# Second RMSNorm of the odd token tiles moved to DMA transposes, with the output projection's loop reordered and norm work spread over its last columns

A Trainium2 kernel in raw Bass for eight cores, reviewed for correctness before it was run.

## The reference

~~~python
import jax, jax.numpy as jnp
from jax import lax
import numpy as np
D_MODEL = 2048
BATCH = 8
SEQ = 2048
DEPTH = 1
HEAD_DIM = 64
N_Q_HEADS = D_MODEL // HEAD_DIM
N_KV_HEADS = 4
GQA_GROUP = N_Q_HEADS // N_KV_HEADS
WINDOW = 128
GLA_HEADS = 4
GLA_DK = (D_MODEL // 2) // GLA_HEADS
GLA_DV = D_MODEL // GLA_HEADS
GLA_GATE_RANK = 16
GLA_GATE_NORMALIZER = 16.0
GLA_CHUNK = 64
FFN_HIDDEN = ((8 * D_MODEL // 3 + 255) // 256) * 256
RMS_EPS = 1e-6
MASK_VALUE = -1e30
IN_WIDTHS = (
    N_Q_HEADS * HEAD_DIM,
    N_KV_HEADS * HEAD_DIM,
    N_KV_HEADS * HEAD_DIM,
    GLA_HEADS * GLA_DK,
    GLA_HEADS * GLA_DK,
    GLA_HEADS * GLA_DV,
    GLA_GATE_RANK,
    GLA_HEADS * GLA_DV,
    D_MODEL,
    D_MODEL,
)
D_IN = sum(IN_WIDTHS)
kernel_name = "hybrid_swa_sink_gla_swiglu_block"
def _rmsnorm(x, w):
    xf = x.astype(jnp.float32)
    y = xf * lax.rsqrt(jnp.mean(xf * xf, axis=-1, keepdims=True) + RMS_EPS)
    return (y * w.astype(jnp.float32)).astype(x.dtype)
def _split_offsets():
    offs, acc = [], 0
    for w in IN_WIDTHS[:-1]:
        acc += w
        offs.append(acc)
    return offs
def _swa_sink_attention(q, k, v, sinks):
    B, T = q.shape[0], q.shape[1]
    nb = T // WINDOW
    qb = q.reshape(B, nb, WINDOW, N_KV_HEADS, GQA_GROUP, HEAD_DIM)
    kb = k.reshape(B, nb, WINDOW, N_KV_HEADS, HEAD_DIM)
    vb = v.reshape(B, nb, WINDOW, N_KV_HEADS, HEAD_DIM)
    k_prev = jnp.concatenate([jnp.zeros_like(kb[:, :1]), kb[:, :-1]], axis=1)
    v_prev = jnp.concatenate([jnp.zeros_like(vb[:, :1]), vb[:, :-1]], axis=1)
    kk = jnp.concatenate([k_prev, kb], axis=2)
    vv = jnp.concatenate([v_prev, vb], axis=2)
    s = jnp.einsum('bnqhgd,bnkhd->bhgnqk', qb, kk).astype(jnp.float32) * (HEAD_DIM ** -0.5)
    qi = jnp.arange(WINDOW)[:, None]
    ki = jnp.arange(2 * WINDOW)[None, :]
    rel = qi + WINDOW - ki
    band = (rel >= 0) & (rel < WINDOW)
    blk = jnp.arange(nb)[:, None, None]
    mask = band[None] & ((blk > 0) | (ki[None] >= WINDOW))
    s = jnp.where(mask, s, MASK_VALUE)
    sink = sinks.astype(jnp.float32).reshape(N_KV_HEADS, GQA_GROUP)[None, :, :, None, None, None]
    sink = jnp.broadcast_to(sink, s.shape[:-1] + (1,))
    p = jax.nn.softmax(jnp.concatenate([s, sink], axis=-1), axis=-1)[..., :-1]
    o = jnp.einsum('bhgnqk,bnkhd->bnqhgd', p.astype(vv.dtype), vv)
    return o.reshape(B, T, N_Q_HEADS * HEAD_DIM)
def _gla(q, k, v, log_a):
    B, T = q.shape[0], q.shape[1]
    nc = T // GLA_CHUNK
    def chunk(t, d):
        return t.astype(jnp.float32).reshape(B, nc, GLA_CHUNK, GLA_HEADS, d).transpose(0, 3, 1, 2, 4)
    qc = chunk(q, GLA_DK) * (GLA_DK ** -0.5)
    kc = chunk(k, GLA_DK)
    vc = chunk(v, GLA_DV)
    g = jnp.cumsum(chunk(log_a, GLA_DK), axis=3)
    g_last = g[..., -1:, :]
    q_dec = qc * jnp.exp(g)
    k_inv = kc * jnp.exp(-g)
    k_to_end = kc * jnp.exp(g_last - g)
    causal = jnp.tril(jnp.ones((GLA_CHUNK, GLA_CHUNK), dtype=bool))
    att = jnp.where(causal, jnp.einsum('bhnid,bhnjd->bhnij', q_dec, k_inv), 0.0)
    o_intra = jnp.einsum('bhnij,bhnjv->bhniv', att, vc)
    upd = jnp.einsum('bhnjd,bhnjv->bhndv', k_to_end, vc)
    decay = jnp.exp(g_last[..., 0, :])
    def step(state, inp):
        d_c, u_c = inp
        return d_c[..., None] * state + u_c, state
    s0 = jnp.zeros((B, GLA_HEADS, GLA_DK, GLA_DV), jnp.float32)
    _, s_prev = lax.scan(step, s0, (jnp.moveaxis(decay, 2, 0), jnp.moveaxis(upd, 2, 0)))
    s_prev = jnp.moveaxis(s_prev, 0, 2)
    o_inter = jnp.einsum('bhnid,bhndv->bhniv', q_dec, s_prev)
    o = o_intra + o_inter
    return o.transpose(0, 2, 3, 1, 4).reshape(B, T, GLA_HEADS, GLA_DV)
def setup_inputs(seed: int = 0) -> dict:
    key = jax.random.key(seed)
    ks = jax.random.split(key, 14)
    f32 = jnp.float32
    def normal(k, shape, scale):
        return jax.random.normal(k, shape, f32) * scale
    return {
        "x": jax.random.normal(ks[0], (BATCH, SEQ, D_MODEL), f32),
        "norm1_w": 1.0 + normal(ks[1], (DEPTH, D_MODEL), 0.02),
        "w_in": normal(ks[2], (DEPTH, D_MODEL, D_IN), D_MODEL ** -0.5),
        "gla_gate_w2": normal(ks[3], (DEPTH, GLA_GATE_RANK, GLA_HEADS * GLA_DK), GLA_GATE_RANK ** -0.5),
        "gla_gate_b": normal(ks[4], (DEPTH, GLA_HEADS * GLA_DK), 0.02),
        "attn_sinks": normal(ks[5], (DEPTH, N_Q_HEADS), 0.5),
        "gla_norm_w": 1.0 + normal(ks[6], (DEPTH, GLA_DV), 0.02),
        "w_out": normal(ks[7], (DEPTH, D_MODEL, D_MODEL), D_MODEL ** -0.5),
        "norm2_w": 1.0 + normal(ks[8], (DEPTH, D_MODEL), 0.02),
        "w_ffn_gate": normal(ks[9], (DEPTH, D_MODEL, FFN_HIDDEN), D_MODEL ** -0.5),
        "w_ffn_up": normal(ks[10], (DEPTH, D_MODEL, FFN_HIDDEN), D_MODEL ** -0.5),
        "w_ffn_down": normal(ks[11], (DEPTH, FFN_HIDDEN, D_MODEL), FFN_HIDDEN ** -0.5),
        "final_norm_w": 1.0 + normal(ks[12], (D_MODEL,), 0.02),
    }
def reference(x, norm1_w, w_in, gla_gate_w2, gla_gate_b, attn_sinks, gla_norm_w, w_out,
              norm2_w, w_ffn_gate, w_ffn_up, w_ffn_down, final_norm_w):
    B, T, _ = x.shape
    offs = _split_offsets()
    h = x
    for l in range(DEPTH):
        u = _rmsnorm(h, norm1_w[l])
        proj = u @ w_in[l]
        aq, ak, av, gq, gk, gv, g_lr, g_r, gate_a, gate_b = jnp.split(proj, offs, axis=-1)
        attn_o = _swa_sink_attention(aq, ak, av, attn_sinks[l])
        gate_logit = (g_lr @ gla_gate_w2[l] + gla_gate_b[l]).astype(jnp.float32)
        log_a = jax.nn.log_sigmoid(gate_logit) / GLA_GATE_NORMALIZER
        gla_o = _gla(gq.reshape(B, T, GLA_HEADS, GLA_DK),
                     gk.reshape(B, T, GLA_HEADS, GLA_DK),
                     gv.reshape(B, T, GLA_HEADS, GLA_DV),
                     log_a.reshape(B, T, GLA_HEADS, GLA_DK))
        gla_o = _rmsnorm(gla_o, gla_norm_w[l]).astype(x.dtype)
        gla_o = gla_o.reshape(B, T, GLA_HEADS * GLA_DV) * jax.nn.silu(g_r)
        merged = jax.nn.sigmoid(gate_a) * attn_o + jax.nn.sigmoid(gate_b) * gla_o
        h = h + merged @ w_out[l]
        v2 = _rmsnorm(h, norm2_w[l])
        ff = jax.nn.silu(v2 @ w_ffn_gate[l]) * (v2 @ w_ffn_up[l])
        h = h + ff @ w_ffn_down[l]
    return _rmsnorm(h, final_norm_w)
~~~

## The kernel before

This version passed the check below.

Parts that the change does not touch are left out, as marked.

~~~python
import numpy as np
import concourse.bass as bass
import concourse.mybir as mybir
from collections import deque
from concourse.bass_utils import run_bass_kernel_spmd
F32 = mybir.dt.float32
BF16 = mybir.dt.bfloat16
AF = mybir.ActivationFunctionType
ALU = mybir.AluOpType
D = 2048
T = 2048
HT = 1024
NTL = HT // 128
KC = D // 128
FF = 5632
HC = FF // 128
DIN = 12816
O_AQ, O_AK, O_AV, O_GQ, O_GK, O_GV, O_GLR, O_GR, O_GA, O_GB = (
    0, 2048, 2304, 2560, 3584, 4608, 6656, 6672, 8720, 10768)
EPS = 1e-6
NEG = -30000.0
KB = 1024
CELL = 256
RING = 4
PIECES = (15, 15, 14)
FIRST = ([((O_AV, 256), (O_GLR, 16)), KC * 272], [((O_AK, 256),), KC * 256], [((O_AQ, 512),), KC * 512],
         [((O_GA, 512),), KC * 512])
ENGS = ("pe", "act", "dve", "pool", "sp")
class Op:
    __slots__ = ("eng", "fn", "deps", "chan", "inc", "signal", "count", "is_dma", "seq")
class Sched:
    def __init__(self, nc):
# ... lines 33 to 37 left out
        self.final_waits = []
    def op(self, eng, fn, reads=(), writes=(), dma=False, chan=None):
        o = Op()
        o.eng = eng
# ... lines 42 to 83 left out
    def emit(self):
        nc = self.nc
        for e in ENGS:
            for o in self.streams[e]:
                for d in o.deps:
                    d.signal = True
        for eng, ops in self.final_waits:
            for d in ops:
                d.signal = True
        sems = {}
        nsem = 0
        for chan, ops in self.chan_ops.items():
            c = 0
            any_sig = False
            for o in ops:
                if o.signal:
                    c += o.inc
                    o.count = c
                    any_sig = True
            if any_sig:
                sems[chan] = nc.alloc_semaphore(name="sm%d" % nsem)
                nsem += 1
        finals = {}
        for eng, ops in self.final_waits:
            finals.setdefault(eng, []).extend(ops)
        handles = {"pe": "tensor", "act": "scalar", "dve": "vector", "pool": "gpsimd", "sp": "sync"}
        with nc.Block() as block:
            for e in ENGS:
# ... lines 112 to 115 left out
                def body(engine, stream=stream, fin=fin):
                    known = {}
                    for o in stream:
                        for d in o.deps:
                            if known.get(d.chan, 0) >= d.count:
                                continue
                            engine.wait_ge(sems[d.chan], d.count)
                            known[d.chan] = d.count
                        ins = o.fn(engine)
                        if o.signal:
                            ins.then_inc(sems[o.chan], o.inc)
                    for d in fin:
                        if known.get(d.chan, 0) >= d.count:
                            continue
                        engine.wait_ge(sems[d.chan], d.count)
                        known[d.chan] = d.count
                block_fn = {"pe": block.tensor, "act": block.scalar, "dve": block.vector, "pool": block.gpsimd,
                            "sp": block.sync}[e]
                block_fn(body)
class Buf:
# ... lines 136 to 169 left out
def build_nc():
    nc = bass.Bass("TRN2", target_bir_lowering=False)
    S = Sched(nc)
    def din(name, shape):
        return nc.dram_tensor(name, list(shape), F32, kind="ExternalInput").ap()
# ... lines 175 to 190 left out
    out = nc.dram_tensor("out", [T, D], F32, kind="ExternalOutput").ap()
    hd = nc.dram_tensor("hd", [T, D], F32, kind="Internal").ap()
    w2d = nc.dram_tensor("w2d", [96, 1024], BF16, kind="Internal").ap()
    sd = nc.dram_tensor("sd", [4, 128, 1024], F32, kind="Internal").ap()
# ... lines 195 to 199 left out
    TOTAL = 212736
# ... lines 201 to 214 left out
    identb = alloc("identb", [128], BF16)
    nw = alloc("nw", [2, KC], F32, at=256)
    sink = alloc("sink", [32], F32, at=384)
    pconst = alloc("pconst", [2], F32, at=512)
# ... lines 219 to 229 left out
    X = alloc("X", [KC, HT], BF16)
    mT = alloc("mT", [KC, HT], BF16)
    M0 = cur[0]
    MSZ = TOTAL - M0
# ... lines 234 to 239 left out
    kT = [alloc("kT", [HT], BF16, at=M0 + o_ * KB) for o_ in (44, 46, 36, 38)]
    vT = alloc("vT", [NTL, 256], BF16, at=c + 8 * KB)
    a_sel = alloc("a_sel", [8, 128], F32, at=c + 12 * KB)
    a_P = [alloc("a_P", [8, 128], BF16, at=c + o_ * KB) for o_ in (16, 18, 68)]
# ... lines 244 to 275 left out
    hboff = [48, 52, 32, 36, 40, 44, 24, 28]
    hb = [alloc("hb", [D], BF16, at=M0 + o_ * KB) for o_ in hboff]
    hsl = [alloc("hsl", [512], F32, at=W0 + 2 * KB * j) for j in range(4)]
    hw = [alloc("hw", [512], F32, at=W0 + 2 * KB * j) for j in range(8)]
# ... lines 280 to 283 left out
    ps = [nc.alloc_psum_tensor("ps%d" % i, [128, 512], F32) for i in range(3)]
    psS = nc.alloc_psum_tensor("psS", [128, 4, 512], F32)
    ps += [psS[:, i, :] for i in range(4)]
    ps.append(nc.alloc_psum_tensor("ps7", [128, 512], F32))
# ... lines 288 to 302 left out
    WQ = {"issued": 0, "used": 0}
    def wkeys(slot, part, nparts):
        return [("w", slot, q) for q in range(4) if q % nparts == part]
    def issue_load():
# ... lines 307 to 311 left out
        for p, (dst_fn, src) in enumerate(parts):
            S.op("pool", (lambda e, dst_fn=dst_fn, src=src, slot=slot: e.dma_start(out=dst_fn(wsl[slot]), in_=src)),
                 writes=wkeys(slot, p, len(parts)), dma=True, chan=("w", slot, p))
        WQ["issued"] = i + 1
    def take():
        i = WQ["used"]
        WQ["used"] = i + 1
# ... lines 319 to 330 left out
    def act(out_ap, in_ap, func, reads, writes, **kw):
        S.op("act", lambda e: e.activation(out=out_ap, in_=in_ap, func=func, **kw), reads=reads, writes=writes)
    def tt(eng, out_ap, a, b, op, reads, writes):
        S.op(eng, lambda e: e.tensor_tensor(out=out_ap, in0=a, in1=b, op=op), reads=reads, writes=writes)
    def stt(out_ap, a, sc, b, op0, op1, reads, writes):
# ... lines 336 to 349 left out
    def memset(eng, ap, v, writes):
        S.op(eng, lambda e: e.memset(ap, v), writes=writes)
    def spdma(out_ap, in_ap, reads, writes, chan):
        return S.op("sp", lambda e: e.dma_start(out=out_ap, in_=in_ap), reads=reads, writes=writes, dma=True, chan=chan)
    def rstd_pool(ss_ap, ss_k, n, f=1.0):
        t_ap, t_k = scol()
        ts("pool", t_ap, ss_ap, f / n, f * EPS, ALU.mult, ALU.add, ss_k, t_k)
        r_ap, r_k = scol()
        tt("pool", r_ap, t_ap, pconst.ap[:, 0:1], ALU.pow, t_k + ["pconst"], r_k)
        return r_ap, r_k
    chain_q = deque()
    side_q = deque()
    def step(q):
        while q:
# ... lines 364 to 366 left out
            except StopIteration:
                q.popleft()
    par = []
    def tick():
        step(chain_q)
        step(side_q)
        for gen in list(par):
            try:
                next(gen)
            except StopIteration:
                par.remove(gen)
    def drain_par():
        while par:
            for gen in list(par):
                try:
                    next(gen)
                except StopIteration:
                    par.remove(gen)
    def spaced(gen):
        for _ in gen:
            yield
            yield
    def sleep(n):
        for _ in range(n):
            yield
# ... lines 392 to 397 left out
    act(ssb.ap[:, 0:1], pconst.ap[:, 0:1], AF.Square, ["pconst"], [("ss", 0, 0)])
    S.op("sp", lambda e: e.dma_start(out=nw.ap[:, 0, :], in_=n1), writes=["nw"], dma=True, chan="c0")
    S.op("sp", lambda e: e.dma_start(out=cst_tmp.ap, in_=cst), writes=cst_tmp.all, dma=True, chan="c2")
    S.op("sp", lambda e: e.dma_start(out=nw.ap[:, 1, :], in_=n2), writes=["nw2"], dma=True, chan="c1")
    S.op("sp", lambda e: e.dma_start(out=sink.ap, in_=sink_l), writes=["sink"], dma=True, chan="c3")
    copy("dve", identb.ap, cst_tmp.ap[:, 0, :], cst_tmp.all, ["identb"])
    copy("dve", tri.ap, cst_tmp.ap[:, 1, :], cst_tmp.all, ["tri"])
    copy("dve", trip.ap, cst_tmp.ap[:, 2, :], cst_tmp.all, ["trip"])
    copy("dve", triq.ap, cst_tmp.ap[:, 3, :], cst_tmp.all, ["triq"])
    S.op("sp", lambda e: e.dma_start(out=gbias.ap, in_=gb_d), writes=["gbias"], dma=True, chan="c4")
    S.op("sp", lambda e: e.dma_start(out=w2m.ap, in_=w2m_d), writes=["w2m"], dma=True, chan="c5")
    for half in range(2):
        f0 = 0
# ... lines 411 to 434 left out
    XTB = [sum([xk(t) for t in range(tb * 4, tb * 4 + 4)], []) for tb in range(2)]
    def transposes(src, src_k, t, nwi, qs=(0, 1, 2, 3)):
        for q in qs:
# ... lines 438 to 445 left out
            S.op("pe", tr, reads=src_k + ["identb"], writes=[("ps", b)])
            sc = nw.ap[:, nwi, q * 4:(q + 1) * 4].unsqueeze(2).to_broadcast([128, 4, 128])
            tt("dve", X.ap[:, q * 4:(q + 1) * 4, t * 128:(t + 1) * 128], tv, sc, ALU.mult,
               [("ps", b), "nw", "nw2"], X.k(q * 4, q * 4 + 4, t * 128, (t + 1) * 128))
    def norm1_load(half, t, buf):
        r0 = half * HT + t * 128
        S.op("pool", lambda e: e.dma_start(out=buf.ap, in_=x[r0:r0 + 128, :]), writes=buf.all, dma=True,
             chan=("xn", buf.off))
    def norm1_tile(half, t, buf):
        ss, ssk = scol()
# ... lines 456 to 459 left out
        yield
        ts("dve", buf.ap, buf.ap, r, None, ALU.mult, None, buf.all + rk, buf.all)
        yield
        transposes(buf.ap, buf.all, t, 0)
# ... lines 464 to 488 left out
    def w2_split():
# ... lines 490 to 494 left out
        copy("dve", p[0], w[0], wt[0].all, wp[0].all)
        tt("dve", w[1], w[0], p[0], ALU.subtract, wt[0].all + wp[0].all, wt[1].all)
        yield
        copy("dve", p[1], w[1], wt[1].all, wp[1].all)
        tt("dve", w[0], w[1], p[1], ALU.subtract, wt[1].all + wp[1].all, wt[0].all)
        yield
        copy("dve", p[2], w[0], wt[0].all, wp[2].all)
        o = w2S.ap[0:96, :]
        ts("dve", o, p[0], w2m.ap[0:96, 0:1], None, ALU.mult, None, wp[0].all + ["w2m"], w2S.all)
        yield
        for j in (1, 2):
            stt(o, p[j], w2m.ap[0:96, j:j + 1], o, ALU.mult, ALU.add, wp[j].all + ["w2m"] + w2S.all, w2S.all)
        spdma(w2d, o, w2S.all, ["w2d"], "w2d")
        yield
    def v_group(t, vslot):
        def evv(b):
# ... lines 511 to 514 left out
            copy("act", vT.ap[:, t, :], ps[b][:, 0:256], [("ps", b)], vT.k(t, t + 1))
            copy("pool", st_.ap[:, 0:48].rearrange("p (a b) -> p a b", a=3), z.unsqueeze(1).to_broadcast([128, 3, 16]),
                 zk, st_.all)
            tt("pool", r1, z, st_.ap[:, 0:16], ALU.subtract, zk + st_.all, rk)
            copy("pool", st_.ap[:, 48:80].rearrange("p (a b) -> p a b", a=2), r1.unsqueeze(1).to_broadcast([128, 2, 16]),
                 rk, st_.all)
            tt("pool", z, r1, st_.ap[:, 48:64], ALU.subtract, rk + st_.all, zk)
            copy("pool", st_.ap[:, 80:96], z, zk, st_.all)
            par.append(glr_tr(t))
        grp_tok(vslot, 0, 272, t, evv)
        tick()
    def k_groups(tb, slot):
        for kp in range(2):
# ... lines 528 to 535 left out
            tick()
    def proj_unit(u, slots, half):
        kvh, tb = u
        st_ = (kvh * 2 + tb) % 2
        aq, asg = a_q[st_], a_sg[st_]
        for pr in range(4):
            def evq(b, pr=pr):
                copy("act", aq.ap[:, pr, :], ps[b][:, :], [("ps", b)], aq.k(pr, pr + 1))
            grp_feat(slots[0], pr * 128, 128, tb, evq)
            if pr == 3 and tb == 1:
                issue_load()
            tick()
        for pr in range(4):
            def evg(b, pr=pr):
                tmp = a_tmp[pr % 2]
                act(tmp.ap, ps[b][:, :], AF.Tanh, [("ps", b)], tmp.all, scale=0.5)
                ts("pool", asg.ap[:, pr, :], tmp.ap, 0.5, 0.5, ALU.mult, ALU.add, tmp.all, asg.k(pr, pr + 1))
            grp_feat(slots[1], pr * 128, 128, tb, evg)
            if pr == 3 and tb == 1:
                issue_load()
# ... lines 556 to 562 left out
    SB = [("ps", 3 + i) for i in range(4)]
    sview = psS[:, :, :].rearrange("p b (c k) -> p (b c) k", c=2)
    def att_blocks(half):
        blocks = [(kvh, tb, n) for kvh in range(4) for tb in range(2) for n in range(4)]
        def scores(i):
# ... lines 568 to 573 left out
            for pr in range(4):
                for hf in range(2):
# ... lines 576 to 579 left out
                    if gb > 0:
                        l.append((o[:, c0:c0 + 256], q, kT[kvh].ap[hs, (gb - 1) * 128:(gb + 1) * 128], True, True))
                    else:
                        if not first:
                            l.append((o[:, c0:c0 + 128], q, kprev.ap[hs, kvh, :], True, True))
                        l.append((o[:, c0 + 128:c0 + 256], q, kT[kvh].ap[hs, 0:128], True, True))
            if gb > 0:
                rd += kT[kvh].f((gb - 1) * 128, (gb + 1) * 128)
# ... lines 588 to 593 left out
            else:
                act(a_sel.ap, sview[:, :, 0:128], AF.Copy, SB, a_sel.all)
            mq = triq.ap.bitcast(mybir.dt.uint16).unsqueeze(1).to_broadcast([128, 8, 128])
            S.op("dve", lambda e: e.copy_predicated(a_sel.ap, mq, sview[:, :, 128:256]), reads=SB + ["triq"],
                 writes=a_sel.all)
            sm = a_sm[i % 4]
            S.op("dve", lambda e: e.tensor_reduce(out=sm.ap[:, 0, :], in_=a_sel.ap, axis=mybir.AxisListType.X,
                                                  op=ALU.max), reads=a_sel.all, writes=sm.all)
            stt(sm.ap[:, 1, :], sm.ap[:, 0, :], -0.125, nsink.ap[:, kvh * 8:(kvh + 1) * 8], ALU.mult, ALU.min,
                sm.all + nsink.all, sm.all)
            sd_ = a_sd[i % 4]
            tt("dve", sd_.ap[:, 0, :], sink.ap[:, kvh * 8:(kvh + 1) * 8], sm.ap[:, 1, :], ALU.add, ["sink"] + sm.all,
               sd_.all)
        def exps(i):
            sm, sd_ = a_sm[i % 4], a_sd[i % 4]
            P = a_P[i % 3]
# ... lines 610 to 613 left out
        def sums(i):
            sd_, P = a_sd[i % 4], a_P[i % 3]
            S.op("dve", lambda e: e.tensor_reduce(out=sd_.ap[:, 2, :], in_=P.ap, axis=mybir.AxisListType.X,
                                                  op=ALU.add), reads=P.all, writes=sd_.all)
            tt("dve", sd_.ap[:, 3, :], sd_.ap[:, 2, :], sd_.ap[:, 1, :], ALU.add, sd_.all, sd_.all)
            S.op("dve", lambda e: e.reciprocal(out=sd_.ap[:, 4, :], in_=sd_.ap[:, 3, :]), reads=sd_.all,
                 writes=sd_.all)
            tt("pool", P.ap, P.ap, sd_.ap[:, 4, :].unsqueeze(2).to_broadcast([128, 8, 128]), ALU.mult, P.all + sd_.all,
               P.all)
        def turn(i):
            pt, P = a_pc[i % 2], a_P[i % 3]
            S.op("sp", lambda e: e.dma_start_transpose(out=pt.ap, in_=P.flat), reads=P.all, writes=pt.all, dma=True,
                 chan=("xb", i % 2))
        def masks(i):
            kvh, tb, n = blocks[i]
            pc = a_pc[i % 2]
            if half * NTL + tb * 4 + n > 0:
                tt("dve", a_pp.ap, pc.ap, trip.ap.unsqueeze(1).to_broadcast([128, 8, 128]), ALU.mult,
                   pc.all + ["trip"], a_pp.all)
            tt("dve", pc.ap, pc.ap, tri.ap.unsqueeze(1).to_broadcast([128, 8, 128]), ALU.mult, pc.all + ["tri"],
               pc.all)
        def pv(i):
            kvh, tb, n = blocks[i]
            gb = tb * 4 + n
            kbs = ([(gb - 1, a_pp)] if half * NTL + gb > 0 else []) + [(gb, a_pc[i % 2])]
            l, rd = [], []
            for j, (blk, pt) in enumerate(kbs):
# ... lines 641 to 647 left out
            asg = a_sg[tb]
            tt("dve", mT.ap[:, kvh * 4:(kvh + 1) * 4, t_:t_ + 128], ps[7][:, :].rearrange("p (a b) -> p a b", a=4),
               asg.ap[:, :, n * 128:(n + 1) * 128], ALU.mult, [("ps", 7)] + asg.k(0, 4, n * 128, (n + 1) * 128),
               mT.k(kvh * 4, kvh * 4 + 4, t_, t_ + 128))
        N = len(blocks)
# ... lines 653 to 668 left out
    def gates_pre(h, tb):
        for dk in range(2):
            b = bank(gbank[0])
            mm([(ps[b][:, :], w2S.ap[0:96, h * 256 + dk * 128:h * 256 + (dk + 1) * 128],
                 glrS.ap[0:96, tb * 512:(tb + 1) * 512], True, True)], w2S.all + glrS.f(tb * 512, (tb + 1) * 512),
               [("ps", b)])
            bc = gbias.ap[:, h * 2 + dk:h * 2 + dk + 1]
# ... lines 676 to 681 left out
        yield
        tt("dve", gm_.flat, gm_.flat, gl_.flat, ALU.subtract, gm_.all + gl_.all, gm_.all)
        for dk in range(2):
            yield
            S.op("dve", lambda e, dk=dk: e.tensor_tensor_scan(out=gl_.ap[:, dk, :], data0=scanm.ap,
                                                              data1=gm_.ap[:, dk, :], initial=0.0, op0=ALU.mult,
                                                              op1=ALU.add),
                 reads=scanm.all + gm_.k(dk, dk + 1), writes=gl_.k(dk, dk + 1))
        yield
        gv = gl_.flat.rearrange("p (a b) -> p a b", a=8)
        mid = gv[:, :, 63:64].to_broadcast([128, 8, 128])
        tt("dve", gm_.flat.rearrange("p (a b) -> p a b", a=8), gv, mid, ALU.subtract, gl_.all, gm_.all)
        yield
    def gates_fin(h, tb):
# ... lines 696 to 714 left out
    def chain_pair(half, h, t0):
        st_, sb_ = Sst[h % 2], Sbf[h % 2]
        sc = g_sc[h % 2]
        def c1(t):
# ... lines 719 to 721 left out
            kk = ki.k(0, 2, t * 128, (t + 1) * 128)
            if half * NTL + t > 0:
                for dk in range(2):
                    act(sb_.ap[:, dk, :], st_.ap[:, dk, :], AF.Copy, st_.k(dk, dk + 1) + [("gsc", h % 2, 2, tb)],
                        sb_.k(dk, dk + 1), scale=sc.ap[:, 2, dk, t:t + 1])
            for dk in range(2):
                s2 = g_S2[dk]
                ts("pool", s2.ap, st_.ap[:, dk, :], sc.ap[:, 0, dk, t:t + 1], None, ALU.mult, None,
                   st_.k(dk, dk + 1) + [("gsc", h % 2, 0, tb)], s2.all)
            b = bank("s")
            mm([(ps[b][:, 0:128], ki.ap[:, dk, cs], qd.ap[:, dk, cs], dk == 0, dk == 1) for dk in range(2)], qk + kk,
               [("ps", b)])
            am = g_attm[t % 2]
            tt("dve", am.ap, ps[b][:, 0:128], tri.ap, ALU.mult, [("ps", b), "tri"], am.all)
            b2 = bank("s")
            tv = trview(b2)
# ... lines 738 to 745 left out
        def c2(t):
# ... lines 747 to 749 left out
            bo = bank("s")
            first = half * NTL + t == 0
            l = [(ps[bo][:, :], am.ap, v.ap, True, first)]
            rd = am.all + v.all
            if not first:
# ... lines 755 to 758 left out
            G = g_G[t % 2]
# ... lines 760 to 764 left out
            for dk in range(2):
                bu = bank("s")
                bus.append(bu)
                mm([(ps[bu][:, :], kt.ap[:, dk * 128:(dk + 1) * 128], v.ap, True, True)], kt.all + v.all, [("ps", bu)])
                s2 = g_S2[dk]
                stt(st_.ap[:, dk, :], ps[bu][:, :], sc.ap[:, 1, dk, t:t + 1], s2.ap, ALU.mult, ALU.add,
                    [("ps", bu), ("gsc", h % 2, 1, tb)] + s2.all, st_.k(dk, dk + 1))
            rs = g_rs[t % 4]
            stt(G.ap, ps[bo][:, :], r, rs.ap, ALU.mult, ALU.mult, [("ps", bo)] + rk + rs.all, G.all)
        def c3(t):
            G = g_G[t % 2]
# ... lines 776 to 784 left out
            mv = mT.ap[:, h * 4:(h + 1) * 4, t * 128:(t + 1) * 128]
            tt("dve", mv, tv, mv, ALU.add, [("ps", b)] + mk_, mk_)
        a, b_ = t0, t0 + 1
        c1(a)
# ... lines 789 to 797 left out
        c3(b_)
        if t0 == NTL - 2 and half == 0 and h < 3:
            spdma(sd[h], st_.flat, st_.all, [("sd", h)], ("ss", h % 2))
        yield
    def gla_head(half, h):
        slot = take()
        for tb in range(2):
            for dk in range(2):
                def evq(b, dk=dk, tb=tb):
                    stt(qd.ap[:, dk, tb * 512:(tb + 1) * 512], ps[b][:, :], 1.0 / 16, eg.ap[:, dk, :], ALU.mult,
                        ALU.mult, [("ps", b)] + eg.k(dk, dk + 1), qd.k(dk, dk + 1, tb * 512, (tb + 1) * 512))
                grp_feat(slot, dk * 128, 128, tb, evq)
                tick()
            for dk in range(2):
                def evk(b, dk=dk, tb=tb):
                    tt("dve", ki.ap[:, dk, tb * 512:(tb + 1) * 512], ps[b][:, :], ei.ap[:, dk, :], ALU.mult,
                       [("ps", b)] + ei.k(dk, dk + 1), ki.k(dk, dk + 1, tb * 512, (tb + 1) * 512))
                grp_feat(slot, 256 + dk * 128, 128, tb, evk)
# ... lines 816 to 820 left out
        def settle():
            drain(chain_q)
            gbank[0] = "s"
            if h == 0 and half == 0:
                copy("pool", vprev.ap, vT.ap[:, NTL - 1, :].rearrange("p (a b) -> p a b", a=4), vT.k(NTL - 1, NTL),
                     vprev.all)
            if h + 1 < 4:
                side_q.append(gates_side(h + 1))
            s_init(half, h)
        if h > 0:
            settle()
        sv, sr, sb2 = take(), take(), take()
        for p in range(4):
            if p > 0:
                chain_q.append(chain_pair(half, h, 2 * p - 2))
            for t in (2 * p, 2 * p + 1):
                def evv(b, t=t):
                    copy("act", g_v[t % 4].ap, ps[b][:, :], [("ps", b)], g_v[t % 4].all)
                grp_tok(sv, 0, 512, t, evv)
                if t == NTL - 1:
                    issue_load()
                tick()
                if h == 0 and t == 1:
                    settle()
            for t in (2 * p, 2 * p + 1):
                def evr(b, t=t):
                    tmp = g_tmp[t % 2]
                    rs = g_rs[t % 4]
                    act(tmp.ap, ps[b][:, :], AF.Tanh, [("ps", b)], tmp.all, scale=0.5)
                    stt(rs.ap, tmp.ap, 1.0, ps[b][:, :], ALU.add, ALU.mult, tmp.all + [("ps", b)], rs.all)
                grp_tok(sr, 0, 512, t, evr)
                if t == NTL - 1:
                    issue_load()
                tick()
            for t in (2 * p, 2 * p + 1):
                def evb(b, t=t):
                    tmp = g_tmp[t % 2]
                    rs = g_rs[t % 4]
                    act(tmp.ap, ps[b][:, :], AF.Tanh, [("ps", b)], tmp.all, scale=0.5)
                    stt(rs.ap, tmp.ap, 1.0, rs.ap, ALU.add, ALU.mult, tmp.all + rs.all, rs.all)
                    tt("pool", rs.ap, rs.ap, gnws.ap, ALU.mult, rs.all + gnws.all, rs.all)
                grp_tok(sb2, 0, 512, t, evb)
                if t == NTL - 1:
                    issue_load()
                tick()
            drain(chain_q)
        drain(side_q)
        chain_q.append(chain_pair(half, h, NTL - 2))
    def hview(half, t, g):
        r0 = half * HT + t * 128
        return hd[r0:r0 + 128, g * 512:(g + 1) * 512]
    def norm2_tile(t):
        s_, sk_ = scol()
        S.op("dve", lambda e: e.tensor_reduce(out=s_, in_=ssb.ap[:, t * 4:t * 4 + 4], axis=mybir.AxisListType.X,
                                              op=ALU.add),
             reads=[("ss", t, g) for g in range(4)], writes=sk_)
        r, rk = rstd_pool(s_, sk_, D)
        yield
        ts("dve", hb[t].ap, hb[t].ap, r, None, ALU.mult, None, hb[t].all + rk, hb[t].all)
        yield
        transposes(hb[t].ap, hb[t].all, t, 1, (0, 1))
        yield
        transposes(hb[t].ap, hb[t].all, t, 1, (2, 3))
        yield
    def wout_stage(half):
        seq = [(g, t) for g in range(4) for t in range(NTL)]
        slots = {}
        def xload(i):
            if i >= len(seq):
                return
            g, t = seq[i]
            r0 = half * HT + t * 128
            spdma(hw[i % 8].ap, x[r0:r0 + 128, g * 512:(g + 1) * 512], [], hw[i % 8].all, ("hl", i % 8))
        def hstore(i):
            if i < 0:
                return
            g, t = seq[i]
            spdma(hview(half, t, g), hw[i % 8].ap, hw[i % 8].all, [("h", half, t, g)], ("hs", i % 8))
        for i in range(6):
            xload(i)
        slot = None
        for i, (g, t) in enumerate(seq):
            if t == 0:
                slot = take()
            if g == 0 and t == 6:
                drain(chain_q)
            b = bank("m")
            mm([(ps[b][:, :], mT.ap[:, k, t * 128:(t + 1) * 128], wsl[slot].ap[:, k, :], k == 0, k == KC - 1)
                for k in range(KC)], wres(slot) + mT.k(0, KC, t * 128, (t + 1) * 128), [("ps", b)])
            if t == NTL - 1:
                issue_load()
            if i >= 2:
                xload(i + 4)
            hs = hw[i % 8]
            tt("dve", hs.ap, ps[b][:, :], hs.ap, ALU.add, [("ps", b)] + hs.all, hs.all)
            hstore(i - 1)
            hk = hb[t].f(g * 512, (g + 1) * 512)
            ssc = ssb.ap[:, t * 4 + g:t * 4 + g + 1]
            S.op("act", lambda e, hs=hs, t=t, g=g, ssc=ssc: e.activation(
                out=hb[t].ap[:, g * 512:(g + 1) * 512], in_=hs.ap, func=AF.Square, accum_out=ssc),
                reads=hs.all, writes=hk + [("ss", t, g)])
            copy("act", hb[t].ap[:, g * 512:(g + 1) * 512], hs.ap, hs.all, hk)
            tick()
            if g == 3:
                par.append(norm2_tile(t))
        hstore(len(seq) - 1)
        if half == 0:
            spdma(sd[3], Sst[1].flat, Sst[1].all, [("sd", 3)], ("ss", 1))
    def ffn_gu(half):
        n = [0]
        sls = [take(), take()]
        order = [(j, sub, 0) for j in range(2) for sub in range(2)]
        order += [(j, sub, 1) for j in range(2) for sub in range(2)]
        order += [(j, sub, tb) for j in range(2, HC // 2) for sub in range(2) for tb in range(2)]
        for j, sub, tb in order:
            if (j, sub, tb) == (0, 0, 1):
                drain_par()
            if (j, sub, tb) == (2, 0, 0) and half == 1:
                load_fnw()
                for t in range(NTL):
                    side_q.append(final_tile(t))
            if (sub, tb) == (0, 0) and j >= 2:
                sls.append(take())
            slot = sls[j]
            hc = j * 2 + sub
            bg = bank("m")
            mm([(ps[bg][:, :], wsl[slot].ap[:, k, sub * 128:(sub + 1) * 128],
                 X.ap[:, k, tb * 512:(tb + 1) * 512], k == 0, k == KC - 1) for k in range(KC)],
               wres(slot) + XTB[tb], [("ps", bg)])
            sl = silu[n[0] % 3]
            n[0] += 1
            act(sl.ap, ps[bg][:, :], AF.Silu, [("ps", bg)], sl.all)
            tick()
            bu = bank("m")
            mm([(ps[bu][:, :], wsl[slot].ap[:, k, 256 + sub * 128:256 + (sub + 1) * 128],
                 X.ap[:, k, tb * 512:(tb + 1) * 512], k == 0, k == KC - 1) for k in range(KC)],
               wres(slot) + XTB[tb], [("ps", bu)])
            tt("dve", ffT.ap[:, hc, tb * 512:(tb + 1) * 512], ps[bu][:, :], sl.ap, ALU.mult,
               [("ps", bu)] + sl.all, ffT.k(hc, hc + 1, tb * 512, (tb + 1) * 512))
            if (sub, tb) == (1, 1):
                issue_load()
            tick()
    out_dmas = []
    def final_rstd(half, t):
        s_, sk_ = scol()
        S.op("dve", lambda e: e.tensor_reduce(out=s_, in_=ssb.ap[:, 32 + t * 4:32 + t * 4 + 4],
                                              axis=mybir.AxisListType.X, op=ALU.add),
             reads=[("ssy", t, g) for g in range(4)], writes=sk_)
        return rstd_pool(s_, sk_, D)
    def final_stt(dst, dk_, r, rk, g):
        stt(dst, dst, r, fnw_sb.ap[:, g * 512:(g + 1) * 512], ALU.mult, ALU.mult,
            dk_ + rk + fnw_sb.f(g * 512, (g + 1) * 512), dk_)
    def final_store(half, t, g, src, sk_, chan):
        r0 = half * HT + t * 128
        out_dmas.append(spdma(out[r0:r0 + 128, g * 512:(g + 1) * 512], src, sk_, [("out", half, t, g)], chan))
    def final_tile(t):
        r, rk = final_rstd(0, t)
        for g in range(4):
            spdma(hsl[g].ap, hview(0, t, g), [("h", 0, t, g)], hsl[g].all, ("hl", g))
            yield
        for _ in sleep(2):
            yield
        for g in range(4):
            final_stt(hsl[g].ap, hsl[g].all, r, rk, g)
            yield
            final_store(0, t, g, hsl[g].ap, hsl[g].all, ("hs", g))
        for _ in sleep(3):
            yield
    tail_ring = []
# ... lines 990 to 993 left out
    def pre_last():
        for g in range(3):
            y, yk = yX.ap[:, 3, g * 512:(g + 1) * 512], yX.k(3, 4, g * 512, (g + 1) * 512)
            tt("pool", y, y, fnw_sb.ap[:, g * 512:(g + 1) * 512], ALU.mult, yk + fnw_sb.f(g * 512, (g + 1) * 512), yk)
            yield
    def tail_last(t):
        r, rk = final_rstd(1, t)
        for g in (0, 3, 1, 2):
# ... lines 1002 to 1004 left out
            elif g == 2:
                ts("dve", y, y, r, None, ALU.mult, None, yk + rk, yk)
            else:
                act(y, y, AF.Copy, yk + rk, yk, scale=r)
# ... lines 1009 to 1029 left out
    def down_evac(half, t, g, b, j):
# ... lines 1031 to 1035 left out
        else:
            dst, dk_ = hs.ap, hs.all
        tt("dve", dst, ps[b][:, :], hs.ap, ALU.add, [("ps", b)] + hs.all, dk_)
        jk = silu[t % 3]
        ssc = ssb.ap[:, 32 + t * 4 + g:32 + t * 4 + g + 1]
# ... lines 1041 to 1044 left out
    def norm1_one(t):
        buf = xnr[t % 2]
        norm1_load(1, t, buf)
        for _ in sleep(10):
            yield
        ss, ssk = scol()
# ... lines 1051 to 1053 left out
        r, rk = rstd_pool(ss, ssk, D)
        for _ in sleep(2):
            yield
        ts("dve", buf.ap, buf.ap, r, None, ALU.mult, None, buf.all + rk, buf.all)
        for _ in sleep(2):
            yield
        for q in range(4):
            transposes(buf.ap, buf.all, t, 0, (q,))
            yield
    def norm1_col(t0):
        for _ in sleep(8 * t0):
            yield
        for t in range(t0, NTL, 2):
            for _ in norm1_one(t):
                yield
    def down_stage(half):
        pools["m"], pools["s"] = [0, 1, 2, 3, 4], [5, 6, 7]
        seq = [(g, t) for g in range(4) for t in range(NTL)]
        def hload(i):
            if i < len(seq):
                g, t = seq[i]
                spdma(hsl[i % 4].ap, hview(half, t, g), [("h", half, t, g)], hsl[i % 4].all, ("hl", i % 4))
        for i in range(3):
# ... lines 1077 to 1084 left out
        for g in range(3):
            sl = [take() for _ in PIECES]
            if g == 0 and half == 0:
                for t in range(2):
                    par.append(norm1_col(t))
            for tg in (0, 4):
                bs = [bank("m") for _ in range(4)]
                for p in range(np3):
                    for t in range(tg, tg + 4):
                        part(p, t, bs[t - tg], sl[p])
                        if tg == 4 and t == NTL - 1:
                            issue_load()
                        if p == np3 - 1:
                            i = g * NTL + t
                            down_evac(half, t, g, bs[t - tg], i % 4)
                            hload(i + 3)
                        tick()
        sl = [take() for _ in PIECES]
        if half == 1:
            fr = [q for q in range(RING) if q not in sl][0]
# ... lines 1105 to 1108 left out
        for tg, step_ in ((0, 4), (4, 1), (5, 1), (6, 1), (7, 1)):
            bs = [bank("m") for _ in range(step_)]
            for p in range(np3):
                for t in range(tg, tg + step_):
                    part(p, t, bs[t - tg], sl[p])
                    if t == NTL - 1:
                        issue_load()
                    if p == np3 - 1:
                        i = 3 * NTL + t
                        down_evac(half, t, 3, bs[t - tg], i % 4)
                        if half == 1:
                            par.append(tail_final(t, i % 4) if t < NTL - 1 else tail_last(t))
                            if t == NTL - 3:
                                par.append(pre_last())
                        if t > 0:
                            hload(i + 2)
# ... lines 1125 to 1127 left out
        pools["m"], pools["s"] = [0, 1, 2], [3, 4, 5, 6, 7]
    n1g = [norm1_tile(0, t, xn0[t]) for t in range(NTL)]
    def norm_step(t, n=1):
        if t < NTL:
            for _ in range(n):
                next(n1g[t])
# ... lines 1134 to 1138 left out
    for half in range(2):
        if half == 1:
            spdma(w2S.ap[0:96, :], w2d, ["w2d"], w2S.all, "w2S")
        S.op("sp", lambda e: e.dma_start(out=gnws.ap, in_=gnw), writes=gnws.all, dma=True, chan="gnw")
        vsl, ksl = take(), take()
        if half == 0:
            norm_step(0)
# ... lines 1146 to 1148 left out
            norm_step(0, 2)
        for t in range(NTL):
            if half == 0:
                norm_step(t + 2)
# ... lines 1153 to 1157 left out
        memset("pool", scanm.ap.rearrange("p (a b) -> p a b", a=4)[:, :, 0:1], 0.0, scanm.all)
        ts("dve", nsink.ap, sink.ap, -1.0, None, ALU.mult, None, ["sink"], nsink.all)
        if half == 0:
            side_q.append(w2_split())
# ... lines 1162 to 1166 left out
        for kvh in range(4):
            slots = (take(), take())
            for tb in range(2):
                proj_unit((kvh, tb), slots, half)
            if kvh == 1:
                gbank[0] = "m"
# ... lines 1173 to 1179 left out
        down_stage(half)
    S.finalize_on("sp", out_dmas)
    S.emit()
    return nc
# ... lines 1184 to 1202 left out
def make_in_maps(inputs, ncores=8):
# ... lines 1204 to 1209 left out
    shared = {
# ... lines 1211 to 1221 left out
        "w2r": np.ascontiguousarray(np.tile(f(inputs["gla_gate_w2"])[0], (6, 1))),
# ... lines 1223 to 1238 left out
~~~

## The change

The change takes half of the second norm's transposes off TensorE. Even tiles keep the PE path. Odd tiles are scaled in `hb[t]`, transposed straight into `X` by four SP DMA transposes, and then multiplied in place by the norm weight on VectorE. `wout_stage` now finishes column groups 2 and 3 tile by tile, so the norms of tiles 0 to 6 can start earlier and overlap the remaining output-projection matmuls. Tiles 0 to 3 are drained before the FFN reads the first half of `X`.

~~~diff
--- before.py
+++ after.py
@@ -868,24 +868,45 @@
         chain_q.append(chain_pair(half, h, NTL - 2))
     def hview(half, t, g):
         r0 = half * HT + t * 128
         return hd[r0:r0 + 128, g * 512:(g + 1) * 512]
-    def norm2_tile(t):
+    def norm2_scale(t):
         s_, sk_ = scol()
         S.op("dve", lambda e: e.tensor_reduce(out=s_, in_=ssb.ap[:, t * 4:t * 4 + 4], axis=mybir.AxisListType.X,
                                               op=ALU.add),
              reads=[("ss", t, g) for g in range(4)], writes=sk_)
         r, rk = rstd_pool(s_, sk_, D)
         yield
         ts("dve", hb[t].ap, hb[t].ap, r, None, ALU.mult, None, hb[t].all + rk, hb[t].all)
-        yield
-        transposes(hb[t].ap, hb[t].all, t, 1, (0, 1))
-        yield
-        transposes(hb[t].ap, hb[t].all, t, 1, (2, 3))
-        yield
+    def norm2_tile(t):
+        for _ in norm2_scale(t):
+            yield
+        if t % 2 == 0:
+            yield
+            transposes(hb[t].ap, hb[t].all, t, 1, (0, 1))
+            yield
+            transposes(hb[t].ap, hb[t].all, t, 1, (2, 3))
+            yield
+            return
+        for q in range(4):
+            S.op("sp", lambda e, q=q: e.dma_start_transpose(out=X.ap[:, q * 4:(q + 1) * 4, t * 128:(t + 1) * 128],
+                                                           in_=hb[t].ap[:, q * 512:(q + 1) * 512]),
+                 reads=hb[t].f(q * 512, (q + 1) * 512), writes=X.k(q * 4, q * 4 + 4, t * 128, (t + 1) * 128),
+                 dma=True, chan=("x2", q))
+            if q % 2:
+                yield
+        for _ in sleep(2):
+            yield
+        for q in range(4):
+            xt = X.ap[:, q * 4:(q + 1) * 4, t * 128:(t + 1) * 128]
+            xq = X.k(q * 4, q * 4 + 4, t * 128, (t + 1) * 128)
+            tt("dve", xt, xt, nw.ap[:, 1, q * 4:(q + 1) * 4].unsqueeze(2).to_broadcast([128, 4, 128]), ALU.mult,
+               xq + ["nw2"], xq)
+            if q % 2:
+                yield
     def wout_stage(half):
-        seq = [(g, t) for g in range(4) for t in range(NTL)]
-        slots = {}
+        seq = [(g, t) for g in range(2) for t in range(NTL)] + [(g, t) for t in range(NTL) for g in (2, 3)]
+        slots, tiles = {}, []
         def xload(i):
             if i >= len(seq):
                 return
             g, t = seq[i]
@@ -900,9 +921,10 @@
             xload(i)
         slot = None
         for i, (g, t) in enumerate(seq):
             if t == 0:
-                slot = take()
+                slots[g] = take()
+            slot = slots[g]
             if g == 0 and t == 6:
                 drain(chain_q)
             b = bank("m")
             mm([(ps[b][:, :], mT.ap[:, k, t * 128:(t + 1) * 128], wsl[slot].ap[:, k, :], k == 0, k == KC - 1)
@@ -921,10 +943,14 @@
                 reads=hs.all, writes=hk + [("ss", t, g)])
             copy("act", hb[t].ap[:, g * 512:(g + 1) * 512], hs.ap, hs.all, hk)
             tick()
             if g == 3:
-                par.append(norm2_tile(t))
+                tiles.append(norm2_tile(t))
+                par.append(tiles[t])
         hstore(len(seq) - 1)
+        for gen in tiles[:4]:
+            for _ in gen:
+                pass
         if half == 0:
             spdma(sd[3], Sst[1].flat, Sst[1].all, [("sd", 3)], ("ss", 1))
     def ffn_gu(half):
         n = [0]
~~~

## The check

The check is the build for the chip, then a run in the instruction-level simulator with its race detector on. The run must end, and the outputs must be finite and agree with the reference within bounds. The ways it can end:

A. it passes
B. a data race: two accesses to the same memory (SBUF, PSUM or DRAM) that nothing orders, a PSUM bank conflict among them
C. a semaphore race: a wait that different increments can meet, or an increment or clear that is not ordered with a wait and can change what the wait sees
D. deadlock or hang: instructions wait on each other for ever, whether the build finds the cycle, the simulator stops, or the run times out
E. NaN or inf turns up in an output or on the way
F. wrong values: finite, but they differ from the reference by more than the check allows
G. a read of memory that was never written or still holds another tile's data, or an access out of bounds
H. the build refuses the kernel: no space, an operand or instruction that the hardware rules do not allow, or a check of the builder such as low-precision accumulation
I. the chip stops the program with an error

## The review, before the run

**Least trusted place: the four semaphores of `chan=("x2", q)`.** Other visible DMA channels are tied to a buffer slot: `("w", slot, p)`, `("hl", i % 8)`, `("hs", i % 8)`, `("xb", i % 2)`, `("xn", buf.off)`. Reusing that slot orders the next DMA behind the consumers of the previous one. The new channel is keyed by `q` alone, while tiles 1, 3, 5 and 7 write disjoint cells of `X` and read different `hb`.

Each tile is appended after its `(t,3)` tick, and there are two ticks per tile. Steps of an odd tile:
- Step 1: reduce and rstd.
- Step 2: scale, then DMA q0 and q1.
- Step 3: DMA q2 and q3.
- Steps 4 and 5: sleep.
- Step 6: multiply q0 and q1.
- Step 7: multiply q2 and q3.

Tile 1 multiplies q0, q1 at tick (4,3) and q2, q3 at tick (5,2). Tile 3 records its scale and DMA q0, q1 at (4,3), and DMA q2, q3 at (5,2).

- **q0, q1:** tile 1 precedes tile 3 in `par`, so DVE runs multiply(1,q0), multiply(1,q1), scale(3). DMA(3,q0) and DMA(3,q1) wait on scale(3), so they are ordered after the old waits.
- **q2, q3:** DMA(3,q2) also needs only scale(3), which stands on DVE before multiply(1,q2). SP's other waits at that point are no later: `hstore(i - 1)` needs the add of (4,3), and `xload(i + 4)` needs accesses from iteration i-4. SP can therefore issue DMA(3,q2) while DVE sits in the add of (5,2), waiting for 16 matmuls.

DVE's wait for 16 on `("x2", 2)` is then unordered with the second DMA's +16. For tiles 3/5, where `xload(i + 4)` returns, nothing shown proves that the first DMA's increments are the ones that meet the wait. The Trainium skill's DMA page warns of exactly this: two DMAs in flight on one semaphore can satisfy a wait before the first has landed. Tiles 3/5 and 5/7 repeat the pattern, the latter at FFN ticks 2 and 3.

A same-channel dependency in the unshown part of `Sched.op` would close this. `emit` adds none: it walks `o.deps` and sums `c += o.inc`. The existing channels do not need such a rule, so the old version passing is no evidence that it exists.

**Checked and found safe**
- Weight ring: g2 and g3 are both taken at t=0. If the ring is full on entry, as the preceding loads suggest, their slots are already issued. `issue_load()` at t=7 still follows each slot's last matmul, in order g0 to g3.
- `hw` ring: `xload`, `hstore` and `hw[i % 8]` all follow the index in `seq`, so the new order is consistent.
- Sums of squares: g0 and g1 are finished for all tiles, and g2 precedes g3, before `norm2_tile(t)` starts.
- FFN: tiles 0 to 3 complete before tb 0 reads `XTB[0]`. Tiles 4 to 7 finish by the eighth FFN tick, before `drain_par()`. An exhausted generator left in `par` is removed on its next step.
- Data hazards: DMA reads `hb[t].f(...)` and writes `X.k(...)`. The multiply and the FFN carry the matching keys.
- Deadlock: recorded dependencies point backwards and each engine runs in recorded order.
- Transpose streams: attention and the new code both issue from SP, so there is one stream.
- Layout: chunk c, partition p of `X` receives feature c*128+p, the same as the PE path. Data is bf16, and 256-byte tile steps satisfy 32-byte alignment if `X` itself is aligned.
- Numerics: transposition in bf16 followed by one multiply equals the old result.
- Closures: `q=q` is bound and `t` is a generator argument.

**Remaining doubt:** the transpose destination now has a middle stride of 1024 elements, where `a_pc` was dense. A builder restriction on that is possible.

Chances: A 37, B 4, C 48, D 1, E 1, F 2, G 1, H 5, I 1.

Forecast: C.

## The result

The version failed with a semaphore race.

~~~text
SemaphoreRace: SP (I-30259) increments semaphore 149:sm49 from 32 to 48 and is not ordered after DVE (I-25321)'s wait for it >= 32, which can be met by SP (I-30243) (incremented it to 32) and also by this update: on hardware the wait may pass after either.
~~~

## The repair

A later version passed the same check. Against the failing version:

~~~diff
--- before.py
+++ after.py
@@ -885,19 +885,19 @@
             transposes(hb[t].ap, hb[t].all, t, 1, (0, 1))
             yield
             transposes(hb[t].ap, hb[t].all, t, 1, (2, 3))
             yield
             return
         for q in range(4):
             S.op("sp", lambda e, q=q: e.dma_start_transpose(out=X.ap[:, q * 4:(q + 1) * 4, t * 128:(t + 1) * 128],
                                                            in_=hb[t].ap[:, q * 512:(q + 1) * 512]),
                  reads=hb[t].f(q * 512, (q + 1) * 512), writes=X.k(q * 4, q * 4 + 4, t * 128, (t + 1) * 128),
-                 dma=True, chan=("x2", q))
+                 dma=True, chan=("x2", t, q))
             if q % 2:
                 yield
         for _ in sleep(2):
             yield
         for q in range(4):
             xt = X.ap[:, q * 4:(q + 1) * 4, t * 128:(t + 1) * 128]
             xq = X.k(q * 4, q * 4 + 4, t * 128, (t + 1) * 128)
             tt("dve", xt, xt, nw.ap[:, 1, q * 4:(q + 1) * 4].unsqueeze(2).to_broadcast([128, 4, 128]), ALU.mult,
                xq + ["nw2"], xq)
~~~

## Why

**The fault.** Four channels serve four odd tiles. The key in `dma=True, chan=("x2", q))` holds no tile, so tiles 1, 3, 5 and 7 add to the same counter for each `q`. Each transpose is waited on by its multiply, so `c += o.inc` gives 16 for tile 1, 32 for tile 3 and 48 for tile 5 in the first half. The second half continues from 64. The message's update from 32 to 48 is therefore tile 5's transpose, and the wait for 32 is tile 3's multiply.

**Why nothing orders them.** `norm2_tile(t)` joins `par` after the tick of (g 3, tile t), and two ticks follow per tile. Its second step records the scale and the transposes q0 and q1. Its third records q2 and q3. Its sixth and seventh record the multiplies.

- Tick of tile 6, g 3: tile 3 records multiplies q0 and q1. Then tile 5 records its scale and transposes q0 and q1.
- Tick of tile 7, g 2: tile 3 records multiplies q2 and q3. Then tile 5 records transposes q2 and q3.

For q0 and q1 the shared counter happens to be safe. VectorE runs tile 3's waits before tile 5's scale, and the transposes wait for that scale.

For q2 and q3 it is not. On VectorE the order is scale of tile 5, add of (tile 7, g 2), then tile 3's multiply with its wait. SP needs only the scale of tile 5. The `hstore(i - 1)` in front of it needs the add of (tile 6, g 3), which comes earlier still, and `xload(i + 4)` returns because i is 30. SP may therefore issue tile 5's transpose while VectorE has not reached the wait.

Data dependencies cannot help. Tiles 3 and 5 use different `hb` buffers and different cells of `X`. The run shows that the left-out part of `Sched.op` supplies no such order either.

**The repair.** One line matters: `dma=True, chan=("x2", t, q))`. It is the only changed line, and the later version passed. Each counter now belongs to one region of `X`.

Within a half it is incremented once. Its next increment comes from the same tile in the second half. That transpose writes the same `X` cells, which are rewritten and read between the two stages, so by the listed `writes=X.k(...)` it follows the earlier multiply. This is a cure: each wait can now be met only by its own transpose. The price is 16 channels in place of 4.

The reordered `seq`, the `slots` and `tiles` lists, the drain of `tiles[:4]`, the weight multiply and the transpose layout are unchanged by the repair, so none of them had to change for the check to pass. The order of `seq` and the weight multiply do take part in the message: the first sets the interleaving traced above, and the second carries the wait.

**Not settled.**
- `sm49` is not named by channel. The repair ties it to the `("x2", q)` family, and the trace narrows it to q2 or q3.
- By the visible lines, tiles 1 and 3 interleave in the same way, with an update from 16 to 32 against a wait for 16, but there `xload(30)` waits on SP for `hstore(22)`, issued after tile 1's transposes. The message names a later pair. Whether that wait, left-out lines or the checker's way of detecting explains this is not shown.
- No run shows what values the failing version would have produced.

## On a chip

It could do harm: the Trainium skill's page "DMA: Bandwidth & Descriptors" says that a later DMA's early engine increments can fill the count on a shared semaphore, and reports stale reads seen on trn2. Here a multiply could then read part of `X` before tile 3's transpose landed, and the late data could overwrite the product. The transpose is issued about four matmul groups before its wait, so it would have to be unusually late; no chip run is shown.

## The review in hindsight

The review named the fault and the letter. The deciding step was to ask what each channel key is tied to, finding `("x2", q)` "keyed by `q` alone", and then to lay the generator steps of two odd tiles side by side. That separated q0 and q1, which the scale orders, from q2 and q3, which it does not.

It worked the pair 1/3 out in full and gave 3/5 and 5/7 as repeats. The message names the count that belongs to 3/5. The argument holds for 3/5, with `xload` out of the way there, but the review gave no ground on which a checker would name one pair before another.

It left open a same-channel dependency in the hidden part of `Sched.op`, and the run closed that doubt. Its doubt about the strided transpose destination is closed too: the repaired version keeps that destination and passes.

## What to carry to other kernels

When a change adds DMAs on a counted semaphore, ask what orders each increment after the wait for the one before it. A key tied to a reused buffer can get that order from the buffer's own dependencies, while a key shared by transfers to disjoint buffers gets none. Trace the steps of two neighbouring trips against each other, because some transfers on such keys may be ordered by accident and others not. One semaphore per in-flight slot, as the Trainium skill's page "DMA: Bandwidth & Descriptors" advises, keeps transfers in different slots from meeting each other's waits; for each slot it must still be checked that its next transfer is ordered after the wait for its last, or after that last transfer's completion.
